# A change to a kernel

A Trainium2 kernel in Tile for eight cores. Each change is traced through the code before it is run; then its result is given, and at the end why.

## The inputs

From the reference program:

~~~python
D_MODEL = 2048
BATCH = 1
SEQ = 1024
DEPTH = 1
DEC_BATCH = 1
DEC_SEQ = 512
PAST_LEN = 128
N_META = 16
MIX_WIDTH = D_MODEL
F_GROUPS = 4
F_GROUP_DIM = 128
F_WIDTH = F_GROUPS * F_GROUP_DIM
MLA_HEADS = 8
Q_LORA = 768
KV_LORA = 512
QK_NOPE = 128
QK_ROPE = 64
V_HEAD = 128
MLA_WIDTH = MLA_HEADS * V_HEAD
ROPE_THETA = 10000.0
DIFF_HEADS = 4
DIFF_QK = 64
DIFF_V = 2 * DIFF_QK
DIFF_WIDTH = DIFF_HEADS * DIFF_V
REL_BUCKETS = 32
REL_MAX_DIST = 128
Q_BLOCK = 128
NORM_EPS = 1e-6
IN_SIZES = [F_WIDTH, Q_LORA, KV_LORA, QK_ROPE,
            DIFF_HEADS * 2 * DIFF_QK, DIFF_HEADS * 2 * DIFF_QK, DIFF_WIDTH, MIX_WIDTH]
IN_WIDTH = sum(IN_SIZES)
IN_SPLITS = [int(v) for v in np.cumsum(IN_SIZES[:-1])]
kernel_name = 'hybrid_fnet_mla_diffattn_encoder'
_drawn_inputs = setup_float32
def setup_float32(seed: int = 0) -> dict:
    key = jax.random.key(0)
    ks = jax.random.split(key, 20)
    nrm = jax.random.normal
    f32 = jnp.float32
    return {
        'x_prompt': nrm(ks[0], (BATCH, SEQ, D_MODEL), f32),
        'x_sample': nrm(ks[1], (DEC_BATCH, DEC_SEQ, D_MODEL), f32),
        'meta_tokens': nrm(ks[2], (N_META, D_MODEL), f32),
        'rel_bias': 0.1 * nrm(ks[3], (REL_BUCKETS, DIFF_HEADS), f32),
        'final_norm': 1.0 + 0.01 * nrm(ks[4], (D_MODEL,), f32),
        'norm_w': 1.0 + 0.01 * nrm(ks[5], (DEPTH, D_MODEL), f32),
        'w_in': nrm(ks[6], (DEPTH, D_MODEL, IN_WIDTH), f32) * D_MODEL ** -0.5,
        'w_fmix': nrm(ks[7], (DEPTH, F_GROUPS, F_GROUP_DIM, F_GROUP_DIM), f32) * F_GROUP_DIM ** -0.5,
        'q_norm': 1.0 + 0.01 * nrm(ks[8], (DEPTH, Q_LORA), f32),
        'w_uq': nrm(ks[9], (DEPTH, Q_LORA, MLA_HEADS * (QK_NOPE + QK_ROPE)), f32) * Q_LORA ** -0.5,
        'kv_norm': 1.0 + 0.01 * nrm(ks[10], (DEPTH, KV_LORA), f32),
        'w_ukv': nrm(ks[11], (DEPTH, KV_LORA, MLA_HEADS * (QK_NOPE + V_HEAD)), f32) * KV_LORA ** -0.5,
        'lam_q1': 0.1 * nrm(ks[12], (DEPTH, DIFF_QK), f32),
        'lam_k1': 0.1 * nrm(ks[13], (DEPTH, DIFF_QK), f32),
        'lam_q2': 0.1 * nrm(ks[14], (DEPTH, DIFF_QK), f32),
        'lam_k2': 0.1 * nrm(ks[15], (DEPTH, DIFF_QK), f32),
        'diff_norm': 1.0 + 0.01 * nrm(ks[16], (DEPTH, DIFF_V), f32),
        'w_o': nrm(ks[17], (DEPTH, MIX_WIDTH, D_MODEL), f32) * MIX_WIDTH ** -0.5,
    }
def setup_float32(seed=0):
    import zlib
    import numpy as np
    out = dict(_drawn_inputs(seed))
    spreads = {}
    factors = {'rel_bias': 12.562,
     'final_norm': 187.014,
     'norm_w': 8.0,
     'q_norm': 28.314,
     'kv_norm': 30.299,
     'lam_q1': 3.529,
     'lam_q2': 200.0,
     'diff_norm': 200.0}
    for name, (base, spread) in spreads.items():
        noise = np.random.default_rng([zlib.crc32(name.encode()), seed]).standard_normal(out[name].shape)
        drawn = base * np.exp(spread * noise) if base else spread * noise
        out[name] = __import__('jax').numpy.asarray(drawn.astype(out[name].dtype))
    for name, factor in factors.items():
        out[name] = (out[name] * factor).astype(out[name].dtype)
    return out
def setup_inputs():
    return {k: jnp.asarray(v).astype(jnp.bfloat16) for k, v in setup_float32(0).items()}
~~~

## The kernel

This version passes the check below. Parts that the changes do not touch are left out, as marked.

~~~python
import numpy as np
import concourse.bass as bass
import concourse.tile as tile
from concourse import mybir
BF = mybir.dt.bfloat16
F16 = mybir.dt.float16
F32 = mybir.dt.float32
I32 = mybir.dt.int32
ACT = mybir.ActivationFunctionType
OP = mybir.AluOpType
AX = mybir.AxisListType
GROUPS = [list(range(8))]
C8 = ("core_a", "core_b", "hbm")
NP_, NS_ = 1040, 528
OFF = 1100
FLEN = 2304
QSCALE = 1.0 / np.sqrt(192.0)
def input_shard_spec():
    return {
        "x_prompt": (None, C8, None),
        "x_sample": (None, C8, None),
        "w_uq": (None, None, C8),
        "w_ukv": (None, None, C8),
        "rel_bias": (None, ("core_a", "core_b")),
        "w_fmix": (None, ("core_a", "core_b"), None, None),
    }
def _bucket(rel):
    n = np.abs(rel)
    large = 8 + sum((n >= t).astype(np.int64) for t in (12, 16, 23, 32, 46, 64, 91))
    return (rel > 0) * 16 + np.where(n < 8, n, large)
def _rope(pos):
    inv = np.float32(10000.0) ** (-np.arange(0, 64, 2, dtype=np.float32) / np.float32(64))
    ang = (pos.astype(np.float32)[:, None] * inv[None, :]).astype(np.float32)
    c, s = np.cos(ang).T, np.sin(ang).T
    return np.concatenate([c, c, -s, s], 0)
def _seq_table(n, nt, tiles):
    t = np.arange(1, nt + 1)
    pos = np.concatenate([np.arange(16, n), np.arange(16)])
    ang = 2 * np.pi * ((pos[:, None] * t[None, :]) % n) / n
    sc = 0.5 / np.sqrt(n)
    out = np.zeros((2, tiles * 128, nt), np.float32)
    out[0, :n] = np.cos(ang) * sc
    out[1, :n] = -np.sin(ang) * sc
    return out.reshape(2 * tiles, 128, nt).astype(np.float16)
# ... lines 45 to 77 left out
def kernel(tc, ins, outs):
    nc = tc.nc
    V, S, PE, G = nc.vector, nc.scalar, nc.tensor, nc.gpsimd
    pid = nc.sync.partition_id()
    par = pid % 2
    C = {n: nc.inline_tensor(a, name="c_" + n) for n, a in _consts().items()}
    w_in = ins["w_in"][0].rearrange("(k p) c -> p k c", p=128)
    frow = nc.dram_tensor("frow_scratch", [1, FLEN], F16)
    with tc.sbuf_pool(name="sb", bufs=1) as sb, tc.psum_pool(name="ps", bufs=2) as ps, tc.manual_schedule():
        cur = {}
        def at(base):
            cur["o"] = base
        def T(name, shape, dt, bufs=1, tag=None, offset=None):
            size = int(np.prod(shape[1:])) * {BF: 2, F16: 2, F32: 4, I32: 4}[dt]
            size = (size + 31) // 32 * 32
            o = cur["o"] if offset is None else offset
            t = sb.tile(shape, dt, name=name, offset=o, bufs=bufs, **({"tag": tag} if tag else {}))
            if offset is None:
                cur["o"] = o + size * bufs
            return t
        def pS(dt=F32):
            return ps.tile([128, 1024], F32, name="pS", tag="S")
        flip = [0]
        def pXT(tag, dt=F32):
            return ps.tile([128, 512 if dt == F32 else 1024], dt, name="p" + tag + str(dt)[-3:], tag=tag, bufs=1)
        def pT(dt=F32):
            flip[0] ^= 1
            return pXT("XT"[flip[0]], dt)
        def pA(dt=F32):
            return ps.tile([128, 512 if dt == F32 else 1024], dt, name="pA" + str(dt)[-3:], tag="A")
        def dep(ins, on):
            tc.add_manual_dep(ins.ins, on.ins.name, mybir.DependencyInfo(mybir.DependencyClass.Sync, mybir.DependencyReason.DATA))
# ... lines 110 to 112 left out
        callP = T("callP", [128, 8, 11, 128], F16)
        rcvfg = T("rcvfg", [128, 8, 3, 2, 64], BF)
        NJ = [64, 64, 32, 32]
        rcvmd = [T(f"rcvmd{i}", [128, 8, 2, 64], BF) for i in range(2)]
        rcvd = T("rcvd", [128, 8, 64], BF)
        rcvm = [T(f"rcvm{i}", [128, 8, 32], BF) for i in range(2)]
        WOWN = cur["o"]
        wv = T("wv", [128, 16, 130], BF)
        wqk = T("wqk", [128, 16, 128], BF)
# ... lines 122 to 124 left out
        RA = cur["o"]
        PERS = RA + 65536
# ... lines 127 to 130 left out
        identb = T("identb", [128, 128], BF)
        onesb = T("onesb", [128, 128], BF)
# ... lines 133 to 138 left out
        gD = T("gD", [128, 1], F32)
# ... lines 140 to 149 left out
        krS = T("krS", [128, 8, 64], F16)
        krP = T("krP", [128, 8, 128], F16)
        fgsrc = T("fgsrc", [128, 8, 3, 2, 64], BF)
        TBP = T("TBP", [128, 1872], BF)
        TBS0 = cur["o"]
        TBS = T("TBS", [128, 912], BF)
        NSM = 32
# ... lines 157 to 159 left out
        def sm():
            nsm[0] += 1
            return sb.tile([128, 4], F32, name=f"sm{nsm[0]}", tag="small", bufs=NSM, offset=cur_small)
# ... lines 163 to 168 left out
        CSQ = cur["o"]
# ... lines 170 to 173 left out
        NWC = 6
        WCOFF = cur["o"]
# ... lines 176 to 186 left out
        HP = T("HP", [128, 1872], F16, offset=ohoff)
        HS = T("HS", [128, 912], F16, offset=ohoff + 3744)
# ... lines 189 to 195 left out
        SY = nc.sync
        def load_wc(k):
            t = sb.tile([128, 1408], BF, name=f"wc{k}", tag="wc", bufs=NWC, offset=WCOFF)
            d = nc.sync.dma_start(out=t[:, 0:1344], in_=w_in[:, k, 512:1856])
            wc.append(t)
            return d
# ... lines 202 to 208 left out
        G.memset(mh[:], -0.5)
        def rsqrt(v, y, sc, eps):
            G.tensor_scalar(y, v, sc, eps, OP.mult, OP.add)
            G.tensor_tensor(y, y, mh[:, 0:1].to_broadcast(list(y.shape)), OP.pow)
            return y
# ... lines 214 to 224 left out
        for x, np_, lo, dg in ((xa, 80, 0, diag[0]), (xb, 128, 80, diag[1])):
# ... lines 226 to 238 left out
        def kcopy(k, E_):
            E_.tensor_copy(wc[k][:, 1344:1376], wc[k][:, 1312:1344])
            E_.tensor_copy(wc[k][:, 1376:1408], wc[k][:, 1280:1312])
# ... lines 242 to 252 left out
        cc = b1.__enter__()
        def gather(cc, i, out, in_, pat="R p k f -> S p R k f"):
            inc = cc.remote_dma_broadcast_einops(out, in_, remote_sem=cc.sems[i], repeat=pat)
            tr = cc.last_trigger
            cc.wait_inc(cc.sems[i], inc, acquire=[out])
            return tr
        def a2a(cc, i, out, in_, pat):
            inc = cc.remote_dma_broadcast_einops(out, in_, remote_sem=cc.sems[i], rearrange=pat)
            cc.wait_inc(cc.sems[i], inc, acquire=[out])
        def gather2(i, out, lo):
            tr, inc = [], 0
            for z in range(2):
                ks = slice(z * 8, z * 8 + 8)
                inc += cc.remote_dma_broadcast_einops(out[:, :, ks, :], hown[:, ks, lo:lo + 64], remote_sem=cc.sems[i], repeat="R p k f -> S p R k f")
                tr.append(cc.last_trigger)
            cc.wait_inc(cc.sems[i], inc, acquire=[out])
            return tr[0]
        gather2(0, hall[0][:], 0)
# ... lines 271 to 296 left out
        def bias1():
            for n in range(5):
                w = min(512, FLEN - n * 512)
                p = pA()
                PE.matmul(p[0:1, 0:w], rb[:], oh[:, n * 512:n * 512 + w], start=True, stop=True)
                S.copy(oh[0:1, n * 512:n * 512 + w], p[0:1, 0:w])
            nc.sync.dma_start(out=frow[:], in_=oh[0:1, :])
            for tl, wd, w0, st in ((HP, 1872, 848, 128), (HS, 912, 400, 64)):
                for hf in range(2):
                    nc.sync.dma_start(out=tl[hf * 64:(hf + 1) * 64, :], in_=bass.AP(frt, OFF - w0 - 63 - st * hf, [[1, 64], [1, wd]]))
        def table(dst, src, rv, a, b, copy):
            p = pS()
            for n in range(a, b, 512):
                w = min(512, b - n)
                PE.matmul(p[:, n - a:n - a + w], rv[:], src[:, n:n + w], start=True, stop=True)
            copy(dst[:, a:b], p[:, 0:b - a])
# ... lines 313 to 317 left out
        def cslot(j):
            b = banks[j // 2]
            return b[:, (j % 2) * 208:(j % 2) * 208 + 208]
        def cstep(k):
            if k >= 4:
                kcopy(k, G)
            for j in range(11):
                PE.matmul(cslot(j), wc[k][:, j * 128:(j + 1) * 128], hown[:, k, :],
                          start=(k == 0 and j % 2 == 0), stop=(k == 15), skip_group_check=True)
        th_off = RA
        nat = lambda c: slice(None) if c == 0 else slice((c - 1) * 64, c * 64)
        def gate(p, out, views):
            t = sb.tile([128, 512], F32, name="th_", tag="th", bufs=2, offset=th_off)
            S.activation(t[:], p[:, :], ACT.Tanh, scale=0.5)
            for o_, i_ in views:
                V.scalar_tensor_tensor(o_(out), i_(t[:]), 1.0, i_(p[:, :]), OP.add, OP.mult)
        def col(w, c):
            p = pA()
            for k in range(16):
                PE.matmul(p[:, :], w[:, k, :], hall[c][:, :, k, :], start=(k == 0), stop=(k == 15))
            return p
        def r8(a):
            return a.rearrange("p (r j) -> p r j", r=8)
        def qviews(c):
            if c < 2:
                return [(lambda a: a, lambda a: a)]
            return [(lambda a, h=h: a[:, h * 256:(h + 1) * 256].rearrange("p (r j) -> p r j", r=8),
                     lambda a, h=h: a.rearrange("p (r j) -> p r j", r=8)[:, :, h * 32:(h + 1) * 32]) for h in range(2)]
        def col_qk(c, p=None):
            p = p or col(wqk, c)
            for o_, i_ in qviews(c):
                S.activation(o_(qk[c][:]), i_(p[:, :]), ACT.Copy, scale=0.125)
            kd = kdS if c == 0 else kdP
            V.tensor_copy(r8(kd[0:64, 16:])[:, :, nat(c)], r8(p[64:128, :]))
# ... lines 352 to 357 left out
        def fold_u():
            V.scalar_tensor_tensor(wuF[:, :, 1:64], wu[:, :, 127:64:-1], coef[:, 2:3], wu[:, :, 1:64], OP.mult, OP.add)
            V.tensor_copy(wuF[:, :, 0:1], wu[:, :, 0:1])
        def r4(a):
            return a.rearrange("p (r j) -> p r j", r=4)
        def col_u(c):
            p = pA()
            for k in range(16):
                for h in range(2):
                    PE.matmul(p[h * 64:(h + 1) * 64, 0:256], wuF[:, k, 0:64], hall[c][:, 4 * h:4 * h + 4, k, :], start=(k == 0), stop=(k == 15))
            S.copy(r4((uS if c == 0 else uP)[:])[:, :, nat(c)], r4(p[:, 0:256]))
        def col_gm(c):
            gate(col(wgm, c), gm[c][:], qviews(c))
        def col_gfd(c):
            gate(col(wgfd, c), fgsrc[:, :, c, 1, :], [(lambda a: a, r8)])
# ... lines 373 to 414 left out
        for lo, hi, dst in ((0, 64, cS), (80, 208, cP), (64, 80, cM)):
# ... lines 416 to 464 left out
        col_gfd(2)
        def vd_tiles(dst, slot, lts):
            p = pT()
            for t, (a0, r0, a1, r1) in enumerate(lts):
                for k in range(16):
                    PE.matmul(p[0:64, t * 129:(t + 1) * 129], a0[:, r0, k, :], wv[:, k, 0:129], start=(k == 0), stop=(k == 15))
                    PE.matmul(p[64:128, t * 129:(t + 1) * 129], a1[:, r1, k, :], wv[:, k, 0:129], start=(k == 0), stop=(k == 15))
            pv = p[:, 0:258].rearrange("p (a b) -> p a b", a=2)
            S.copy(dst, pv[:, :, 0:128])
            V.tensor_copy(u64[:, slot:slot + 2].unsqueeze(2), pv[:, :, 128:129])
        def vd_P(n):
            vd_tiles(vdP[:, 2 * n:2 * n + 2, :], 4 + 2 * n, [(hall[1], t, hall[2], t) for t in (2 * n, 2 * n + 1)])
# ... lines 477 to 481 left out
        sgn = coef[:, 2:3]
        def outer(dst, np_, slot, n):
            G.tensor_tensor(dst, u64[0:np_, slot:slot + n].unsqueeze(2).to_broadcast([np_, n, 128]), a64b[0:np_, :].unsqueeze(1).to_broadcast([np_, n, 128]), OP.mult)
        def fx(a):
# ... lines 486 to 504 left out
        def seq_S():
            p = pT()
            for t in range(5):
                PE.matmul(p[:, 0:264], xfS[:, t, :] if t < 4 else xfM[:], tabS[:, t, :], start=(t == 0), stop=(t == 4))
            S.copy(yfP[:, 0:249], p[:, 15:264])
            V.tensor_scalar(yfP[:, 249:512], p[:, 262::-1], sgn, None, OP.mult)
            G.tensor_copy(fgsrc[:, :, 0, 0, :], r8(yfP[:, 0:512]))
        def seq_P():
            p = pS()
            for t in range(9):
                lt = xfP[:, t, :] if t < 8 else xfM[:]
                PE.matmul(p[:, 0:512], lt, tabP[:, t, 0:512], start=(t == 0), stop=(t == 8))
                PE.matmul(p[:, 512:520], lt, tabP[:, t, 512:520], start=(t == 0), stop=(t == 8))
            S.copy(yfQ[:, 0:505], p[:, 15:520])
            V.tensor_scalar(yfQ[:, 505:1024], p[:, 518::-1], sgn, None, OP.mult)
            G.tensor_copy(fgsrc[:, :, 1:3, 0, :], yfQ[:].rearrange("p (r c j) -> p r c j", r=8, c=2))
            a2a(cc, 5, rcvfg[:].rearrange("p r c k j -> p r (c k j)"), fgsrc[:].rearrange("p r c k j -> p r (c k j)"), "R p S f -> S p R f")
# ... lines 522 to 528 left out
        def load_wo(z):
            w_ = T("wo_a" if z == 0 else "wo_b", [128, 8, 2048], BF, offset=RA + 32768 * z)
            for k in range(0, 8, 2):
                nc.sync.dma_start(out=w_[:, k:k + 2, :], in_=wo_d[:, 8 * z + k:8 * z + k + 2, :])
            wo.append(w_)
        wo = []
        def vd_S(h):
            vd_tiles(vdS[:, 2 * h:2 * h + 2, :], 2 * h, [(hall[0], 2 * t, hall[0], 2 * t + 1) for t in (2 * h, 2 * h + 1)])
# ... lines 537 to 543 left out
        HH = T("HH", [128, 1584], F16, offset=ohoff)
        rev4 = T("rev4", [128, 128], F16, offset=ohoff + 3200)
        nc.sync.dma_start(out=rev4[:], in_=C["rev4"][:])
        for r in range(4):
            nc.sync.dma_start(out=HH[r * 32:(r + 1) * 32, :], in_=bass.AP(frt, OFF - 624 - 31 - 128 * r, [[1, 32], [1, 1584]]))
        at(0)
        qn = [T(f"qn{c}", [128, 512], F16) for c in range(3)]
        qr = [T(f"qr{c}", [128, 512], F16) for c in range(3)]
        knS = T("knS", [128, 512], F16)
        vS = T("vS", [128, 4, 128], F16)
        knM = T("knM", [128, 16], F16)
        vM = T("vM", [128, 128], F16)
        knP = T("knP", [128, 1024], F16)
        vP = T("vP", [128, 8, 128], F16)
        TBH = T("TBH", [128, 1584], BF)
        assert cur["o"] <= 16384
        G.memset(vM[:], 0.0)
        def meta_kv():
            p = pA()
            for k in range(4):
                PE.matmul(p[:, 0:16], wkvF[:, k, 0:128], cM[:, 6 + k, :], start=(k == 0), stop=(k == 3))
            S.copy(knM[:], p[:, 0:16])
            p = pA()
            for k in range(4):
                PE.matmul(p[0:16, 0:128], cM[:, 6 + k, :], wkvF[:, k, 128:256], start=(k == 0), stop=(k == 3))
            S.copy(vM[0:16, :], p[0:16, 0:128])
# ... lines 570 to 586 left out
        def kS_up():
            p = pT()
            for k in range(4):
                PE.matmul(p[:, :], wkvF[:, k, 0:128], callS[:, :, 6 + k, :], start=(k == 0), stop=(k == 3))
            V.tensor_copy(knS[:], p[:, :])
            G.tensor_copy(krS[:], callS[:, :, 10, :])
        def vS_up():
            p = pT()
            for t in range(4):
                for k in range(4):
                    for e in range(2):
                        PE.matmul(p[e * 64:(e + 1) * 64, t * 128:(t + 1) * 128], callS[:, 2 * t + e, 6 + k, :], wkvF[:, k, 128:256], start=(k == 0), stop=(k == 3))
            V.tensor_copy(vS[:].rearrange("p a b -> p (a b)"), p[:, :])
        def kP_up(n):
            p = pT()
            for k in range(4):
                PE.matmul(p[:, :], wkvF[:, k, 0:128], callP[:, 4 * n:4 * n + 4, 6 + k, :], start=(k == 0), stop=(k == 3))
            S.copy(knP[:, n * 512:(n + 1) * 512], p[:, :])
        def vP_up(h):
            p = pT()
            for t in range(4):
                for k in range(4):
                    PE.matmul(p[:, t * 128:(t + 1) * 128], callP[:, 4 * h + t, 6 + k, :], wkvF[:, k, 128:256], start=(k == 0), stop=(k == 3))
            V.tensor_copy(vP[:, 4 * h:4 * h + 4, :].rearrange("p a b -> p (a b)"), p[:, :])
        def pb_zero():
            for b in Pb:
                G.memset(b[:, 1040:1152], 0.0)
        def krP_up():
            G.tensor_copy(krP[:], callP[:, :, 10, :])
# ... lines 616 to 622 left out
        at(49152)
        PBS0 = cur["o"]
        PbS = [T(f"PbS{i}", [128, 640], F16) for i in range(3)]
        SMO = cur["o"]
        at(SMO + 2560)
        mdsrc = [T(f"mdsrc{i}", [128, 8, 2, NJ[i]], BF) for i in range(2)]
        assert cur["o"] <= 60416
        at(60416)
        dsrc = T("dsrc", [128, 8, 64], BF)
        msrc = [T(f"msrc{i}", [128, 8, 32], BF) for i in range(2)]
        ZT0 = cur["o"]
        zt = T("zt", [128, 1024], F32)
        og = T("og", [128, 1024], BF)
        XRES0 = cur["o"]
        xres = T("xres", [128, 1024], BF)
        gfn = T("gfn", [128, 1024], BF)
        YK0 = cur["o"]
        at(YK0 + 512)
        DSUM0 = cur["o"]
        at(DSUM0 + 512)
        dsq = T("dsq", [128, 4, 64], BF)
        dg = T("dg", [128, 256], F16)
        dva = T("dva", [128, 4], F32)
        dvb = T("dvb", [128, 4], F32)
        DS2 = cur["o"]
        LATE = DS2 + 1024
# ... lines 649 to 654 left out
        ogall = [T(f"ogall{i}", [128, 8, 1024], BF) for i in range(2)]
# ... lines 656 to 659 left out
        def wb(ch, i):
            return 400 - 128 * i if ch == 0 else 848 - 256 * i if ch == 1 else 624 - 64 - 32 * (ch - 2) - 512 * i
        TBs = [TBS, TBP, TBH, TBH]
        def qsl(ch, i):
            o = 256 * (ch - 2) if ch >= 2 else 0
            return min(ch, 2), slice(o + i * 128, o + (i + 1) * 128)
        MO = [0, 512, 1024, 1280]
        def attend_meta(ch):
            SEQ = ch == 0
            kd, TB = (kdS if SEQ else kdP), TBs[ch]
            ni = NJ[ch] // 16
            pm = pT()
            for i in range(ni):
                c, qs = qsl(ch, i)
                PE.matmul(pm[:, i * 16:(i + 1) * 16], qn[c][:, qs], knM[:], start=True, stop=False)
                PE.matmul(pm[:, i * 16:(i + 1) * 16], qr[c][:, qs], cM[:, 10, :], start=False, stop=True)
            for i in range(ni):
                c, qs = qsl(ch, i)
                PE.matmul(pm[:, 64 + i * 16:64 + (i + 1) * 16], qk[c][:, qs], kd[:, 0:16], start=True, stop=True)
            smm = sb.tile([128, ni, 16], F32, name=f"smm{ch}", offset=SMO + MO[ch])
            smd = sb.tile([128, ni, 16], F32, name=f"smd{ch}", offset=SMO + MO[ch] + 64 * ni)
            V.tensor_copy(smm[:].rearrange("p a b -> p (a b)"), pm[:, 0:16 * ni])
            for i in range(ni):
                V.tensor_tensor(smd[:, i, :], pm[:, 64 + i * 16:64 + (i + 1) * 16], TB[:, wb(ch, i) - 16:wb(ch, i)], OP.add)
            mm = T(f"mm{ch}", [128, ni], F32, offset=SMO + 2304 + 64 * ch)
            md = T(f"md{ch}", [128, ni], F32, offset=SMO + 2336 + 64 * ch)
            V.tensor_reduce(mm[:], smm[:], AX.X, OP.max)
            V.tensor_reduce(md[:], smd[:], AX.X, OP.max)
            meta[ch] = ((smm, mm), (smd, md))
        class Unit:
            pass
        units = []
        order = [(ch, i, kind) for ch in range(2) for i in range(4) for kind in range(2)]
        order += [(ch, i, kind) for kind in (1, 0) for ch in (2, 3) for i in range(2)]
        nk = [0, 0]
        for ch, i, kind in order:
            u = Unit()
            u.ch, u.i, u.kind, u.n = ch, i, kind, len(units)
# ... lines 698 to 703 left out
        def st_scores(u):
# ... lines 705 to 709 left out
            P_ = u.P = (PbS if u.SEQ else Pb)[u.n % 3]
# ... lines 711 to 719 left out
            else:
# ... lines 721 to 724 left out
                TB = TBs[ch]
# ... lines 726 to 730 left out
        def st_exp(u):
            nx, ls, nm = u.nx, u.ls, u.nm
            if u.kind == 1:
                S.activation(u.P[:, 0:nx + 16], u.src, ACT.Exp, bias=nm[:, 0:1], accum_out=ls[:, 2:3])
            else:
                S.activation(u.P[:, 0:nx], u.src, ACT.Exp, bias=nm[:, 0:1], accum_out=ls[:, 0:1])
                S.activation(u.P[:, nx:nx + 16], u.smet[:, u.i, :], ACT.Exp, bias=nm[:, 0:1], accum_out=ls[:, 1:2])
        held = [False]
        def st_trA(u):
            PT = u.PT = PTt[u.n % 2]
            n1 = min(5, u.nt + 1)
            pt = pXT("T", F16)
            for t in range(n1):
                PE.transpose(pt[:, t * 128:(t + 1) * 128], u.P[:, t * 128:(t + 1) * 128], ident[:])
            V.tensor_copy(PT[:, 0:n1, :].rearrange("p a b -> p (a b)"), pt[:, 0:n1 * 128])
            u.rl = rl = sm()
            if u.kind == 0:
                V.tensor_scalar(u.ls[:, 2:3], u.ls[:, 0:1], u.ls[:, 1:2], 2.0, OP.add, OP.mult)
            V.reciprocal(rl[:, 0:1], u.ls[:, 2:3])
        def st_trB(u):
            if u.nt + 1 > 5:
                pt = pA(F16)
                for t in range(5, 9):
                    PE.transpose(pt[:, (t - 5) * 128:(t - 4) * 128], u.P[:, t * 128:(t + 1) * 128], ident[:])
                S.copy(u.PT[:, 5:9, :].rearrange("p a b -> p (a b)"), pt[:, 0:512])
        def st_av(u):
            po = pA()
            if u.kind == 0:
                vx, vm = (vS if u.SEQ else vP), vM
            else:
                vx, vm = (vdS if u.SEQ else vdP), vdM
            for t in range(u.nt + 1):
                PE.matmul(po[:, 0:128], u.PT[:, t, :], vx[:, t, :] if t < u.nt else vm[:], start=(t == 0), stop=(t == u.nt))
            u.osb = osb = sb.tile([128, 128], BF, name=f"osb{u.kind}", tag="osb", bufs=3, offset=SMO + 1536)
            S.activation(osb[:], po[:, 0:128], ACT.Copy, scale=u.rl[:, 0:1])
        def st_out(u):
            pt2 = pA(BF)
            PE.transpose(pt2[:, 0:128], u.osb[:], identb[:])
            rr = 128 // NJ[u.ch]
            rs_ = slice(rr * u.i, rr * (u.i + 1))
            if u.ch < 2:
                dst = mdsrc[u.ch][:, rs_, u.kind, :]
            elif u.kind == 0:
                dst = msrc[u.ch - 2][:, rs_, :]
            else:
                dst = dsrc[:, rs_, 32 * (u.ch - 2):32 * (u.ch - 1)]
            pv = pt2[:, 0:128].rearrange("p (r j) -> p r j", r=rr)
            c, qs = qsl(u.ch, u.i)
            if u.kind == 0:
                u.last = V.tensor_tensor(dst, pv, gm[c][:, qs].rearrange("p (r j) -> p r j", r=rr), OP.mult)
            else:
                u.last = S.activation(dst, pv, ACT.Copy, scale=lamt[:, 3:4])
        eps_d = 1e-5
        pj = {}
        at(LATE)
        ykf = T("ykf", [128, 3, 4, 64], BF)
        gfn4 = T("gfn4", [128, 512], BF)
        pair4 = T("pair4", [128, 128], F32)
        assert cur["o"] <= 82944
        xr = [xres, T("xr1", [128, 1024], BF, offset=PBS0), T("xr2", [128, 512], BF, offset=PBS0 + 2048), T("xr3", [128, 512], BF, offset=XRES0)]
        ogs = [og, og, T("og2", [128, 512], BF, offset=TBS0), T("og3", [128, 512], BF, offset=XRES0 + 1024)]
        zts = [zt, zt, T("zt2", [128, 512], F32, offset=ZT0), T("zt3", [128, 512], F32, offset=ZT0 + 2048)]
        def load_gf():
            for hf in range(2):
                nc.sync.dma_start(out=gfn[hf * 64:(hf + 1) * 64, :], in_=bass.AP(fnap.tensor, hf * 1024, [[0, 64], [1, 1024]]))
            for g in range(4):
                nc.sync.dma_start(out=gfn4[g * 32:(g + 1) * 32, :], in_=bass.AP(fnap.tensor, g * 512, [[0, 32], [1, 512]]))
            nc.sync.dma_start(out=pair4[:], in_=C["pair4"][:])
        def load_x(ch):
            nj = NJ[ch]
            w = 16 * nj
            src = ins["x_sample"][0] if ch == 0 else ins["x_prompt"][0, 0:64] if ch == 1 else ins["x_prompt"][0, 32 * ch:32 * ch + 32]
            for g in range(128 // nj):
                nc.sync.dma_start(out=xr[ch][g * nj:(g + 1) * nj, :], in_=src[:, g * w:(g + 1) * w])
        def pj_fnet(ch):
            dsum = T(f"dsum{ch}", [128, 4, 64], F32, offset=DS2)
            G.tensor_tensor(dsum[:], rcvfg[:, 0::2, ch, 0, :], rcvfg[:, 1::2, ch, 0, :], OP.add)
            G.tensor_tensor(ykf[0:64, ch, :, :], dsum[0:64], rcvfg[0:64, 0::2, ch, 1, :], OP.mult)
            G.tensor_tensor(ykf[64:128, ch, :, :], dsum[64:128], rcvfg[64:128, 1::2, ch, 1, :], OP.mult)
        def dview(c):
            return rcvd[:, :, :] if c == 2 else rcvmd[c][:, :, 1, :]
        def pj_prep(c):
            rm = dview(c)
            ds2 = pj[c, "d"] = sb.tile([128, 4, 64], F32, name=f"ds2_{c}", offset=DS2)
            steps.append(lambda: V.tensor_tensor(ds2[:], rm[:, 0::2, :], rm[:, 1::2, :], OP.add))
            steps.append(lambda: V.tensor_tensor(dsq[:], ds2[:], ds2[:], OP.mult))
        def pj_norm(c):
            pq = pA()
            df = dsq[:].rearrange("p a b -> p (a b)")
            for g in range(2):
                PE.matmul(pq[:, g:g + 1], df[:, g * 128:(g + 1) * 128], onesb[:, 0:1], start=True, stop=True)
            V.tensor_copy(dva[:, 0:2], pq[:, 0:2])
            y = rsqrt(dva[:, 0:2], dvb[:, 0:2], 1.0 / 128, 1e-5)
            for g in range(2):
                steps.append(lambda g=g: V.tensor_scalar(dg[:, g * 128:(g + 1) * 128], ident[:], y[:, g:g + 1], None, OP.mult))
        def pj_norm2(c):
            pr = pA()
            PE.matmul(pr[:, 0:256], onesb[:], dg[:], start=True, stop=True)
            ds2 = pj[c, "d"]
            d2 = ds2[:].rearrange("p a b -> p (a b)")
            ykd = pj[c, "yk"] = T(f"ykd{c}", [128, 4, 64], BF, offset=YK0)
            g = rcvfg[:, :, c, 1, :]
            steps.append(lambda: V.scalar_tensor_tensor(d2, d2, gD[:, 0:1], pr[:, 0:256], OP.mult, OP.mult))
            steps.append(lambda: V.tensor_tensor(ykd[0:64], ds2[0:64], g[0:64, 1::2, :], OP.mult))
            steps.append(lambda: V.tensor_tensor(ykd[64:128], ds2[64:128], g[64:128, 0::2, :], OP.mult))
        steps = []
        def step(n=1):
            for _ in range(n):
                if steps:
                    steps.pop(0)()
        def pj_mm(ch, half, ks, last=False):
            nj = NJ[ch]
            w = 16 * nj
            first = (ch, half) not in pj
            if first:
                pj[ch, half] = pXT("X")
                held[0] = True
            p = pj[ch, half]
            hs = slice(32 * (ch - 2), 32 * (ch - 1)) if ch >= 2 else slice(0, 64)
            c = min(ch, 2)
            for i, k in enumerate(ks):
                if k < 4:
                    lt = ykf[:, c, k, hs]
                elif k < 12:
                    lt = rcvmd[ch][:, k - 4, 0, :] if ch < 2 else rcvm[ch - 2][:, k - 4, :]
                else:
                    lt = pj[c, "yk"][:, k - 12, hs]
                wt = wo[k // 8][:, k % 8, :]
                for g in range(128 // nj):
                    PE.matmul(p[g * nj:(g + 1) * nj, :], lt, wt[:, g * w + half * 512:g * w + (half + 1) * 512],
                              start=(first and i == 0), stop=(last and i == len(ks) - 1), **({"tile_position": (0, g * nj)} if nj == 32 else {}))
        def pj_zt(ch, half=0):
            p = pj[ch, half]
            held[0] = False
            if half == 0:
                pj[ch, "ss"] = T(f"ss{ch}", [128, 4], F32, offset=DSUM0 + 32 * ch)
            ss = pj[ch, "ss"]
            sl = slice(half * 512, (half + 1) * 512)
            V.tensor_tensor(zts[ch][:, sl], p[:, :], xr[ch][:, sl], OP.add)
            S.activation(ogs[ch][:, sl], zts[ch][:, sl], ACT.Square, accum_out=ss[:, half:half + 1])
        def pj_fin(ch):
            ss = pj[ch, "ss"]
            v1, a1, a2 = (T(f"fin{ch}{x}", [128, 4], F32, offset=DSUM0 + 128 + 96 * ch + 32 * x) for x in range(3))
            pq = pA()
            m = NJ[ch] // 32
            PE.matmul(pq[:, 0:m], (pairM if ch < 2 else pair4)[:], ss[:, 0:m], start=True, stop=True)
            S.copy(v1[:, 2:2 + m], pq[:, 0:m])
            if m == 2:
                G.tensor_tensor(v1[:, 2:3], v1[:, 2:3], v1[:, 3:4], OP.add)
            rz = rsqrt(v1[:, 2:3], a1[:, 0:1], 1.0 / 2048, 1e-6)
            pj[ch, "rz"] = rz
        def pj_og(ch):
            V.scalar_tensor_tensor(ogs[ch][:], zts[ch][:], pj[ch, "rz"], (gfn if ch < 2 else gfn4)[:], OP.mult, OP.mult)
        def pj_send(ch, sem):
            gather(cc, sem, ogall[ch][:], ogs[ch][:], "R p f -> S p R f")
        def pj_store(ch, after=None):
            nj = NJ[ch]
            w = 16 * nj
            for g in range(128 // nj):
                src = ogall[ch][g * nj:(g + 1) * nj, :, :]
                if ch == 0:
                    dst = outs[1][0].rearrange("(r j) d -> j r d", r=8)
                elif ch == 1:
                    dst = outs[0][0].rearrange("(r c j) d -> c j r d", r=8, c=2)[0]
                else:
                    dst = outs[0][0].rearrange("(r c j) d -> c j r d", r=8, c=4)[ch]
                d = nc.sync.dma_start(out=dst[:, :, g * w:(g + 1) * w], in_=src)
                if after is not None:
                    dep(d, after)
        MDP = "R p S k f -> S p R k f"
        b2 = None
        N = len(units)
        plan = {}
        def enter_b2():
            nonlocal b2, cc
            b1.__exit__(None, None, None)
            b2 = tc.collective(replica_groups=GROUPS, shared_outs=[r[:] for r in rcvmd + [rcvd] + rcvm] + [ogall[0][:], ogall[1][:]], sems=7)
            cc = b2.__enter__()
        def at_iter(n, f, *a):
            plan.setdefault(n, []).append(lambda: f(*a))
        early = {}
        def filler(n, f, *a):
            early.setdefault(n, []).append(lambda: f(*a))
# ... lines 914 to 939 left out
        for ch in range(3):
# ... lines 941 to 943 left out
        at_iter(13, pj_mm, 0, 0, range(4, 12))
        at_iter(14, pj_norm2, 0)
        at_iter(14, pj_mm, 0, 0, range(0, 4))
        at_iter(16, pj_mm, 0, 0, range(12, 16), True)
        at_iter(16, pj_zt, 0, 0)
        at_iter(17, pj_mm, 0, 1, range(0, 8))
        at_iter(18, pj_mm, 0, 1, range(8, 16), True)
        at_iter(18, pj_zt, 0, 1)
        at_iter(19, load_x, 3)
        at_iter(19, pj_fin, 0)
        at_iter(19, pj_prep, 1)
        at_iter(20, pj_og, 0)
        at_iter(20, pj_send, 0, 5)
        at_iter(20, pj_norm, 1)
        at_iter(20, pj_mm, 1, 0, range(4, 12))
        at_iter(21, pj_norm2, 1)
        at_iter(21, pj_mm, 1, 0, range(0, 4))
        at_iter(22, pj_mm, 1, 0, range(12, 16), True)
        at_iter(22, pj_zt, 1, 0)
        at_iter(23, pj_mm, 1, 1, range(0, 8))
        at_iter(24, pj_prep, 2)
        at_iter(24, pj_mm, 1, 1, range(8, 16), True)
        at_iter(24, pj_zt, 1, 1)
        at_iter(25, pj_norm, 2)
        at_iter(25, pj_mm, 2, 0, range(0, 4))
        at_iter(25, pj_fin, 1)
        at_iter(26, pj_norm2, 2)
        at_iter(26, pj_og, 1)
        at_iter(26, pj_send, 1, 6)
        sends = {7: (0, rcvmd[0], mdsrc[0]), 15: (1, rcvmd[1], mdsrc[1]), 19: (2, rcvd, dsrc), 21: (3, rcvm[0], msrc[0]), 23: (4, rcvm[1], msrc[1])}
        attend_meta(0)
        for n in range(N + 3):
            if n < N:
# ... lines 977 to 991 left out
            if 0 <= n - 3 < N:
                u = units[n - 3]
                st_out(u)
                if u.n in sends:
                    i, r_, m_ = sends[u.n]
                    a2a(cc, i, r_[:], m_[:], MDP if i < 2 else "R p S f -> S p R f")
                    if u.n == 19:
                        pj_store(0, u.last)
            if n >= N:
                step(3)
                for f in plan.get(n, []):
                    f()
        pj_store(1, units[-1].last)
        step(20)
        pj_mm(2, 0, range(4, 12))
        pj_mm(2, 0, range(12, 16), True)
        pj_zt(2)
        pj_mm(3, 0, range(0, 4))
        pj_mm(3, 0, range(12, 16))
        pj_fin(2)
        b2.__exit__(None, None, None)
        pj_og(2)
        pj_mm(3, 0, range(4, 12), True)
        ogall += [T(f"ogall{i}", [128, 8, 512], BF, offset=16384 + 8192 * (i - 2)) for i in (2, 3)]
        with tc.collective(replica_groups=GROUPS, shared_outs=[ogall[2][:], ogall[3][:]], sems=2) as c4:
            cc = c4
            pj_send(2, 0)
            pj_store(2)
            pj_zt(3)
            pj_fin(3)
            pj_og(3)
            pj_send(3, 1)
            pj_store(3)
~~~

## The check

Each version is built for the chip and then run in the instruction-level simulator with its race detector on. The run must end, and the outputs must be finite and agree with the reference within bounds. A version can fail by a data race, a semaphore race, a deadlock, NaN or inf, wrong values, a read of memory that it has not written, or a refusal by the build. The simulator fills memory that was never written with NaN and refuses most reads of bytes that still belong to an earlier tile. Tile gives a tile its slot at its first write; tiles of one tag take their slots in the order in which the code first writes them, while other ready work may be reordered; a deadlock over slots is found when the kernel is built.

## Change 1, to the kernel above

~~~diff
--- before.py
+++ after.py
@@ -113,9 +113,9 @@
         callP = T("callP", [128, 8, 11, 128], F16)
         rcvfg = T("rcvfg", [128, 8, 3, 2, 64], BF)
         NJ = [64, 64, 32, 32]
-        rcvmd = [T(f"rcvmd{i}", [128, 8, 2, 64], BF) for i in range(2)]
-        rcvd = T("rcvd", [128, 8, 64], BF)
-        rcvm = [T(f"rcvm{i}", [128, 8, 32], BF) for i in range(2)]
+        rcvmd = [T(f"rcvmd{i}", [128, 8, 2, NJ[i]], BF) for i in range(3)]
+        rcvd3 = T("rcvd3", [128, 8, 32], BF)
+        rcvm3 = T("rcvm3", [128, 8, 32], BF)
         WOWN = cur["o"]
         wv = T("wv", [128, 16, 130], BF)
         wqk = T("wqk", [128, 16, 128], BF)
@@ -150,6 +150,7 @@
         krS = T("krS", [128, 8, 64], F16)
         krP = T("krP", [128, 8, 128], F16)
         fgsrc = T("fgsrc", [128, 8, 3, 2, 64], BF)
+        TBP0 = cur["o"]
         TBP = T("TBP", [128, 1872], BF)
         TBS0 = cur["o"]
         TBS = T("TBS", [128, 912], BF)
@@ -547,10 +548,11 @@
         for r in range(4):
             nc.sync.dma_start(out=HH[r * 32:(r + 1) * 32, :], in_=bass.AP(frt, OFF - 624 - 31 - 128 * r, [[1, 32], [1, 1584]]))
         at(0)
-        qn = [T(f"qn{c}", [128, 512], F16) for c in range(3)]
-        qr = [T(f"qr{c}", [128, 512], F16) for c in range(3)]
+        qn, qr = [T("qn0", [128, 512], F16)], [T("qr0", [128, 512], F16)]
         knS = T("knS", [128, 512], F16)
         vS = T("vS", [128, 4, 128], F16)
+        qn += [T(f"qn{c}", [128, 512], F16) for c in (1, 2)]
+        qr += [T(f"qr{c}", [128, 512], F16) for c in (1, 2)]
         knM = T("knM", [128, 16], F16)
         vM = T("vM", [128, 128], F16)
         knP = T("knP", [128, 1024], F16)
@@ -623,13 +625,15 @@
         at(49152)
         PBS0 = cur["o"]
         PbS = [T(f"PbS{i}", [128, 640], F16) for i in range(3)]
-        SMO = cur["o"]
+        SMO = PBS0 + 4096
         at(SMO + 2560)
+        MDS0 = cur["o"]
         mdsrc = [T(f"mdsrc{i}", [128, 8, 2, NJ[i]], BF) for i in range(2)]
         assert cur["o"] <= 60416
         at(60416)
-        dsrc = T("dsrc", [128, 8, 64], BF)
-        msrc = [T(f"msrc{i}", [128, 8, 32], BF) for i in range(2)]
+        mdsrc += [T("mdsrc2", [128, 8, 2, 32], BF)]
+        dsrc3 = T("dsrc3", [128, 8, 32], BF)
+        msrc3 = T("msrc3", [128, 8, 32], BF)
         ZT0 = cur["o"]
         zt = T("zt", [128, 1024], F32)
         og = T("og", [128, 1024], BF)
@@ -640,7 +644,7 @@
         at(YK0 + 512)
         DSUM0 = cur["o"]
         at(DSUM0 + 512)
-        dsq = T("dsq", [128, 4, 64], BF)
+        dsq = T("dsq", [128, 256], BF)
         dg = T("dg", [128, 256], F16)
         dva = T("dva", [128, 4], F32)
         dvb = T("dvb", [128, 4], F32)
@@ -690,7 +694,7 @@
             pass
         units = []
         order = [(ch, i, kind) for ch in range(2) for i in range(4) for kind in range(2)]
-        order += [(ch, i, kind) for kind in (1, 0) for ch in (2, 3) for i in range(2)]
+        order += [(ch, i, kind) for ch in (2, 3) for kind in (1, 0) for i in range(2)]
         nk = [0, 0]
         for ch, i, kind in order:
             u = Unit()
@@ -735,7 +739,6 @@
             else:
                 S.activation(u.P[:, 0:nx], u.src, ACT.Exp, bias=nm[:, 0:1], accum_out=ls[:, 0:1])
                 S.activation(u.P[:, nx:nx + 16], u.smet[:, u.i, :], ACT.Exp, bias=nm[:, 0:1], accum_out=ls[:, 1:2])
-        held = [False]
         def st_trA(u):
             PT = u.PT = PTt[u.n % 2]
             n1 = min(5, u.nt + 1)
@@ -768,12 +771,10 @@
             PE.transpose(pt2[:, 0:128], u.osb[:], identb[:])
             rr = 128 // NJ[u.ch]
             rs_ = slice(rr * u.i, rr * (u.i + 1))
-            if u.ch < 2:
+            if u.ch < 3:
                 dst = mdsrc[u.ch][:, rs_, u.kind, :]
-            elif u.kind == 0:
-                dst = msrc[u.ch - 2][:, rs_, :]
             else:
-                dst = dsrc[:, rs_, 32 * (u.ch - 2):32 * (u.ch - 1)]
+                dst = (msrc3 if u.kind == 0 else dsrc3)[:, rs_, :]
             pv = pt2[:, 0:128].rearrange("p (r j) -> p r j", r=rr)
             c, qs = qsl(u.ch, u.i)
             if u.kind == 0:
@@ -786,10 +787,9 @@
         ykf = T("ykf", [128, 3, 4, 64], BF)
         gfn4 = T("gfn4", [128, 512], BF)
         pair4 = T("pair4", [128, 128], F32)
-        assert cur["o"] <= 82944
-        xr = [xres, T("xr1", [128, 1024], BF, offset=PBS0), T("xr2", [128, 512], BF, offset=PBS0 + 2048), T("xr3", [128, 512], BF, offset=XRES0)]
-        ogs = [og, og, T("og2", [128, 512], BF, offset=TBS0), T("og3", [128, 512], BF, offset=XRES0 + 1024)]
-        zts = [zt, zt, T("zt2", [128, 512], F32, offset=ZT0), T("zt3", [128, 512], F32, offset=ZT0 + 2048)]
+        xr = [xres, T("xr1", [128, 1024], BF), T("xr2", [128, 512], BF), T("xr3", [128, 512], BF, offset=XRES0)]
+        ogs = [og, og, T("og2", [128, 512], BF, offset=TBP0 + 4096), T("og3", [128, 512], BF, offset=XRES0 + 1024)]
+        assert cur["o"] <= 82944, cur["o"]
         def load_gf():
             for hf in range(2):
                 nc.sync.dma_start(out=gfn[hf * 64:(hf + 1) * 64, :], in_=bass.AP(fnap.tensor, hf * 1024, [[0, 64], [1, 1024]]))
@@ -808,29 +808,30 @@
             G.tensor_tensor(ykf[0:64, ch, :, :], dsum[0:64], rcvfg[0:64, 0::2, ch, 1, :], OP.mult)
             G.tensor_tensor(ykf[64:128, ch, :, :], dsum[64:128], rcvfg[64:128, 1::2, ch, 1, :], OP.mult)
         def dview(c):
-            return rcvd[:, :, :] if c == 2 else rcvmd[c][:, :, 1, :]
+            return rcvd3[:, :, :] if c == 3 else rcvmd[c][:, :, 1, :]
         def pj_prep(c):
-            rm = dview(c)
-            ds2 = pj[c, "d"] = sb.tile([128, 4, 64], F32, name=f"ds2_{c}", offset=DS2)
+            rm, nj = dview(c), NJ[c]
+            ds2 = pj[c, "d"] = sb.tile([128, 4, nj], F32, name=f"ds2_{c}", offset=DS2 + (512 if c == 3 else 0))
             steps.append(lambda: V.tensor_tensor(ds2[:], rm[:, 0::2, :], rm[:, 1::2, :], OP.add))
-            steps.append(lambda: V.tensor_tensor(dsq[:], ds2[:], ds2[:], OP.mult))
+            steps.append(lambda: V.tensor_tensor(dsq[:, 0:4 * nj], ds2[:].rearrange("p a b -> p (a b)"), ds2[:].rearrange("p a b -> p (a b)"), OP.mult))
         def pj_norm(c):
-            pq = pA()
-            df = dsq[:].rearrange("p a b -> p (a b)")
-            for g in range(2):
-                PE.matmul(pq[:, g:g + 1], df[:, g * 128:(g + 1) * 128], onesb[:, 0:1], start=True, stop=True)
-            V.tensor_copy(dva[:, 0:2], pq[:, 0:2])
-            y = rsqrt(dva[:, 0:2], dvb[:, 0:2], 1.0 / 128, 1e-5)
-            for g in range(2):
+            pq = pXT("T")
+            m = NJ[c] // 32
+            for g in range(m):
+                PE.matmul(pq[:, g:g + 1], dsq[:, g * 128:(g + 1) * 128], onesb[:, 0:1], start=True, stop=True)
+            V.tensor_copy(dva[:, 0:m], pq[:, 0:m])
+            y = rsqrt(dva[:, 0:m], dvb[:, 0:m], 1.0 / 128, 1e-5)
+            for g in range(m):
                 steps.append(lambda g=g: V.tensor_scalar(dg[:, g * 128:(g + 1) * 128], ident[:], y[:, g:g + 1], None, OP.mult))
         def pj_norm2(c):
-            pr = pA()
-            PE.matmul(pr[:, 0:256], onesb[:], dg[:], start=True, stop=True)
+            pr = pXT("T")
+            nj = NJ[c]
+            PE.matmul(pr[:, 0:4 * nj], onesb[:], dg[:, 0:4 * nj], start=True, stop=True)
             ds2 = pj[c, "d"]
             d2 = ds2[:].rearrange("p a b -> p (a b)")
-            ykd = pj[c, "yk"] = T(f"ykd{c}", [128, 4, 64], BF, offset=YK0)
-            g = rcvfg[:, :, c, 1, :]
-            steps.append(lambda: V.scalar_tensor_tensor(d2, d2, gD[:, 0:1], pr[:, 0:256], OP.mult, OP.mult))
+            ykd = pj[c, "yk"] = T(f"ykd{c}", [128, 4, nj], BF, offset=YK0 + (256 if c == 3 else 0))
+            g = rcvfg[:, :, c, 1, :] if c < 2 else rcvfg[:, :, 2, 1, 32 * (c - 2):32 * (c - 1)]
+            V.scalar_tensor_tensor(d2, d2, gD[:, 0:1], pr[:, 0:4 * nj], OP.mult, OP.mult)
             steps.append(lambda: V.tensor_tensor(ykd[0:64], ds2[0:64], g[0:64, 1::2, :], OP.mult))
             steps.append(lambda: V.tensor_tensor(ykd[64:128], ds2[64:128], g[64:128, 0::2, :], OP.mult))
         steps = []
@@ -843,31 +844,35 @@
             w = 16 * nj
             first = (ch, half) not in pj
             if first:
-                pj[ch, half] = pXT("X")
-                held[0] = True
+                pj[ch, half] = pS()[:, 0:512] if ch == 3 else pXT("X")
             p = pj[ch, half]
             hs = slice(32 * (ch - 2), 32 * (ch - 1)) if ch >= 2 else slice(0, 64)
             c = min(ch, 2)
+            if first and ch >= 2:
+                PE.matmul(p[:, :], identb[:], xr[ch][:], start=True, stop=False)
+                first = False
             for i, k in enumerate(ks):
                 if k < 4:
                     lt = ykf[:, c, k, hs]
                 elif k < 12:
-                    lt = rcvmd[ch][:, k - 4, 0, :] if ch < 2 else rcvm[ch - 2][:, k - 4, :]
+                    lt = rcvmd[ch][:, k - 4, 0, :] if ch < 3 else rcvm3[:, k - 4, :]
                 else:
-                    lt = pj[c, "yk"][:, k - 12, hs]
+                    lt = pj[ch, "yk"][:, k - 12, :]
                 wt = wo[k // 8][:, k % 8, :]
                 for g in range(128 // nj):
                     PE.matmul(p[g * nj:(g + 1) * nj, :], lt, wt[:, g * w + half * 512:g * w + (half + 1) * 512],
                               start=(first and i == 0), stop=(last and i == len(ks) - 1), **({"tile_position": (0, g * nj)} if nj == 32 else {}))
         def pj_zt(ch, half=0):
             p = pj[ch, half]
-            held[0] = False
             if half == 0:
                 pj[ch, "ss"] = T(f"ss{ch}", [128, 4], F32, offset=DSUM0 + 32 * ch)
             ss = pj[ch, "ss"]
             sl = slice(half * 512, (half + 1) * 512)
-            V.tensor_tensor(zts[ch][:, sl], p[:, :], xr[ch][:, sl], OP.add)
-            S.activation(ogs[ch][:, sl], zts[ch][:, sl], ACT.Square, accum_out=ss[:, half:half + 1])
+            src = p[:, :]
+            if ch < 2:
+                src = zt[:, sl]
+                V.tensor_tensor(src, p[:, :], xr[ch][:, sl], OP.add)
+            S.activation(ogs[ch][:, sl], src, ACT.Square, accum_out=ss[:, half:half + 1])
         def pj_fin(ch):
             ss = pj[ch, "ss"]
             v1, a1, a2 = (T(f"fin{ch}{x}", [128, 4], F32, offset=DSUM0 + 128 + 96 * ch + 32 * x) for x in range(3))
@@ -879,22 +884,32 @@
                 G.tensor_tensor(v1[:, 2:3], v1[:, 2:3], v1[:, 3:4], OP.add)
             rz = rsqrt(v1[:, 2:3], a1[:, 0:1], 1.0 / 2048, 1e-6)
             pj[ch, "rz"] = rz
-        def pj_og(ch):
-            V.scalar_tensor_tensor(ogs[ch][:], zts[ch][:], pj[ch, "rz"], (gfn if ch < 2 else gfn4)[:], OP.mult, OP.mult)
-        def pj_send(ch, sem):
-            gather(cc, sem, ogall[ch][:], ogs[ch][:], "R p f -> S p R f")
-        def pj_store(ch, after=None):
+        def pj_og(ch, z=None):
+            if z is None:
+                V.scalar_tensor_tensor(ogs[ch][:], zt[:], pj[ch, "rz"], gfn[:], OP.mult, OP.mult)
+                return
+            sl = slice(z * 256, (z + 1) * 256)
+            V.scalar_tensor_tensor(ogs[ch][:, sl], pj[ch, 0][:, sl], pj[ch, "rz"], gfn4[:, sl], OP.mult, OP.mult)
+        def pj_send(ch, sem, z=None):
+            if z is None:
+                gather(cc, sem, ogall[ch][:], ogs[ch][:], "R p f -> S p R f")
+            else:
+                gather(cc, sem, ogall[ch][z][:], ogs[ch][:, z * 256:(z + 1) * 256], "R p f -> S p R f")
+        def pj_store(ch, after=None, z=None):
             nj = NJ[ch]
             w = 16 * nj
             for g in range(128 // nj):
-                src = ogall[ch][g * nj:(g + 1) * nj, :, :]
+                gs = slice(g * nj, (g + 1) * nj)
                 if ch == 0:
                     dst = outs[1][0].rearrange("(r j) d -> j r d", r=8)
                 elif ch == 1:
                     dst = outs[0][0].rearrange("(r c j) d -> c j r d", r=8, c=2)[0]
                 else:
                     dst = outs[0][0].rearrange("(r c j) d -> c j r d", r=8, c=4)[ch]
-                d = nc.sync.dma_start(out=dst[:, :, g * w:(g + 1) * w], in_=src)
+                if z is None:
+                    d = nc.sync.dma_start(out=dst[:, :, g * w:(g + 1) * w], in_=ogall[ch][gs, :, :])
+                else:
+                    d = nc.sync.dma_start(out=dst[:, :, g * w + z * 256:g * w + (z + 1) * 256], in_=ogall[ch][z][gs, :, :])
                 if after is not None:
                     dep(d, after)
         MDP = "R p S k f -> S p R k f"
@@ -904,7 +919,14 @@
         def enter_b2():
             nonlocal b2, cc
             b1.__exit__(None, None, None)
-            b2 = tc.collective(replica_groups=GROUPS, shared_outs=[r[:] for r in rcvmd + [rcvd] + rcvm] + [ogall[0][:], ogall[1][:]], sems=7)
+            b2 = tc.collective(replica_groups=GROUPS, shared_outs=[rcvmd[0][:], rcvmd[1][:], ogall[0][:]], sems=3)
+            cc = b2.__enter__()
+        def enter_b3():
+            nonlocal b2, cc
+            b2.__exit__(None, None, None)
+            for ch, offs in ((2, (0, PBS0)), (3, (MDS0, TBP0))):
+                ogall.append([T(f"ogall{ch}{z}", [128, 8, 256], BF, offset=offs[z]) for z in range(2)])
+            b2 = tc.collective(replica_groups=GROUPS, shared_outs=[rcvmd[2][:], rcvd3[:], rcvm3[:], ogall[1][:]] + [ogall[ch][z][:] for ch in (2, 3) for z in range(2)], sems=8)
             cc = b2.__enter__()
         def at_iter(n, f, *a):
             plan.setdefault(n, []).append(lambda: f(*a))
@@ -944,33 +966,35 @@
         at_iter(13, pj_mm, 0, 0, range(4, 12))
         at_iter(14, pj_norm2, 0)
         at_iter(14, pj_mm, 0, 0, range(0, 4))
-        at_iter(16, pj_mm, 0, 0, range(12, 16), True)
-        at_iter(16, pj_zt, 0, 0)
-        at_iter(17, pj_mm, 0, 1, range(0, 8))
-        at_iter(18, pj_mm, 0, 1, range(8, 16), True)
-        at_iter(18, pj_zt, 0, 1)
-        at_iter(19, load_x, 3)
-        at_iter(19, pj_fin, 0)
+        at_iter(15, pj_mm, 0, 0, range(12, 16), True)
+        at_iter(15, pj_zt, 0, 0)
+        at_iter(16, pj_mm, 0, 1, range(0, 8))
+        at_iter(17, pj_mm, 0, 1, range(8, 16), True)
+        at_iter(17, pj_zt, 0, 1)
+        at_iter(18, load_x, 3)
+        at_iter(18, pj_fin, 0)
+        at_iter(19, pj_og, 0)
+        at_iter(19, pj_send, 0, 2)
         at_iter(19, pj_prep, 1)
-        at_iter(20, pj_og, 0)
-        at_iter(20, pj_send, 0, 5)
         at_iter(20, pj_norm, 1)
         at_iter(20, pj_mm, 1, 0, range(4, 12))
+        at_iter(21, enter_b3)
         at_iter(21, pj_norm2, 1)
         at_iter(21, pj_mm, 1, 0, range(0, 4))
         at_iter(22, pj_mm, 1, 0, range(12, 16), True)
         at_iter(22, pj_zt, 1, 0)
-        at_iter(23, pj_mm, 1, 1, range(0, 8))
+        at_iter(23, pj_mm, 1, 1, range(0, 16), True)
+        at_iter(23, pj_zt, 1, 1)
         at_iter(24, pj_prep, 2)
-        at_iter(24, pj_mm, 1, 1, range(8, 16), True)
-        at_iter(24, pj_zt, 1, 1)
+        at_iter(24, pj_mm, 2, 0, range(0, 4))
+        at_iter(24, pj_fin, 1)
         at_iter(25, pj_norm, 2)
-        at_iter(25, pj_mm, 2, 0, range(0, 4))
-        at_iter(25, pj_fin, 1)
+        at_iter(25, pj_og, 1)
+        at_iter(25, pj_send, 1, 3)
+        at_iter(25, pj_mm, 2, 0, range(4, 12))
         at_iter(26, pj_norm2, 2)
-        at_iter(26, pj_og, 1)
-        at_iter(26, pj_send, 1, 6)
-        sends = {7: (0, rcvmd[0], mdsrc[0]), 15: (1, rcvmd[1], mdsrc[1]), 19: (2, rcvd, dsrc), 21: (3, rcvm[0], msrc[0]), 23: (4, rcvm[1], msrc[1])}
+        at_iter(26, pj_prep, 3)
+        sends = {7: (0, rcvmd[0], mdsrc[0]), 15: (1, rcvmd[1], mdsrc[1]), 19: (0, rcvmd[2], mdsrc[2]), 21: (1, rcvd3, dsrc3), 23: (2, rcvm3, msrc3)}
         attend_meta(0)
         for n in range(N + 3):
             if n < N:
@@ -994,31 +1018,35 @@
                 st_out(u)
                 if u.n in sends:
                     i, r_, m_ = sends[u.n]
-                    a2a(cc, i, r_[:], m_[:], MDP if i < 2 else "R p S f -> S p R f")
+                    a2a(cc, i, r_[:], m_[:], MDP if u.n < 20 else "R p S f -> S p R f")
                     if u.n == 19:
                         pj_store(0, u.last)
             if n >= N:
                 step(3)
                 for f in plan.get(n, []):
                     f()
-        pj_store(1, units[-1].last)
         step(20)
-        pj_mm(2, 0, range(4, 12))
         pj_mm(2, 0, range(12, 16), True)
         pj_zt(2)
+        pj_store(1, units[-1].last)
+        pj_norm(3)
+        step(20)
         pj_mm(3, 0, range(0, 4))
+        pj_fin(2)
+        for z in range(2):
+            pj_og(2, z)
+            pj_send(2, 4 + z, z)
+        pj_norm2(3)
+        step(20)
+        for z in range(2):
+            pj_store(2, None, z)
         pj_mm(3, 0, range(12, 16))
-        pj_fin(2)
+        pj_mm(3, 0, range(4, 12), True)
+        pj_zt(3)
+        pj_fin(3)
+        for z in range(2):
+            pj_og(3, z)
+            pj_send(3, 6 + z, z)
+        for z in range(2):
+            pj_store(3, None, z)
         b2.__exit__(None, None, None)
-        pj_og(2)
-        pj_mm(3, 0, range(4, 12), True)
-        ogall += [T(f"ogall{i}", [128, 8, 512], BF, offset=16384 + 8192 * (i - 2)) for i in (2, 3)]
-        with tc.collective(replica_groups=GROUPS, shared_outs=[ogall[2][:], ogall[3][:]], sems=2) as c4:
-            cc = c4
-            pj_send(2, 0)
-            pj_store(2)
-            pj_zt(3)
-            pj_fin(3)
-            pj_og(3)
-            pj_send(3, 1)
-            pj_store(3)
~~~

### Trace

1. The hunks, in order.
   - Receive buffers: `rcvmd` gets a third entry, and `rcvd3`/`rcvm3` replace `rcvd`/`rcvm`.
   - `TBP0` is named. The order of qn, qr, knS and vS changes.
   - `SMO = PBS0 + 4096`, `MDS0` is named, and `mdsrc[2]`, `dsrc3`, `msrc3` appear. `dsq` becomes flat.
   - The unit order for ch 2 and 3 changes, `held` is removed, and `st_out` gets new destinations.
   - xr1, xr2 and og2 move; zt2 and zt3 vanish.
   - `pj_prep`, `pj_norm` and `pj_norm2` work per ch.
   - `pj_mm` adds x by an identity matmul, and ch 3 uses tag S. `pj_zt`, `pj_og`, `pj_send` and `pj_store` handle quarters z.
   - b2 has 3 semaphores. b3 is new, with 8.
   - The plan, the sends and the tail are reordered.

2. Receive sizes. Old: 2·2048 + 1024 + 2·512 = 6144 bytes. New: 2048 + 2048 + 8·2·32·2 = 1024, then 512 + 512, again 6144. `WOWN` stays where it was.

3. Late space, in bytes. From 60416: mdsrc2 1024, dsrc3 512, msrc3 512 give ZT0 = 62464. zt gives 66560, og 68608, xres 70656, gfn 72704 = YK0. DSUM0 = 73216, then 73728. dsq 74240, dg 74752, dva and dvb 74816 = DS2. LATE = 75840. ykf 77376, gfn4 78400, pair4 78912, xr1 80960, xr2 81984. The assert allows 82944. In the SMO block, 49152 + 4096 + 2560 = 55808 = MDS0, plus 4096 is 59904, under 60416.

4. Do the new ogall pieces (8·256·2 = 4096 bytes each) land on live data?
   - Offset 0 to 4096 now holds exactly qn0, qr0, knS and vS (4·1024). All serve ch 0 only, units 0 to 7.
   - PBS0 to +4096 covers PbS (3840 bytes), also ch 0 only. xr1 and xr2 have left it, and SMO begins at its end.
   - MDS0 to +4096 is mdsrc0 and mdsrc1, whose sends fall at n = 10 and 18 in b2.
   - TBP0 to +4096 is TBP (3744) and 352 bytes of TBS, last needed by ch 1, unit 15. og2 takes +4096 to +5120, inside TBS's end at +5568.
   
   `enter_b3` runs at 21, first does `b2.__exit__`, then lists all four pieces in `shared_outs`. Listing them closes remote writes arriving early.

5. Unit order: 16, 17 are ch 2 kind 1; 18, 19 ch 2 kind 0; 20, 21 ch 3 kind 1; 22, 23 ch 3 kind 0. `sends` at 19, 21 and 23 send mdsrc[2], dsrc3, msrc3, each fully written by then. For ch 2, rr = 4, so i = 0, 1 fills rows 0:4 and 4:8 of `[128, 8, 2, 32]`. `MDP if u.n < 20` matches the shapes.

6. Which semaphores? b2: 0 at n=10, 1 at n=18, 2 at iteration 19; `sems=3` suffices. b3: 0 at n=22 (after `enter_b3` at 21), 1 at n=24, 3 at iteration 25, 2 at n=26, then 4, 5, 6, 7. No index serves two transfers in one collective.

7. Does a deferred step come too late? `pj_norm2` now has two deferred steps instead of three. Ch 0: norm2 at 14, its ykd read at 15, formerly 16. The number popped per early iteration is in unseen lines. Yet the passing version needed all three of ch 1's steps popped between plan 21 and plan 22, so two fit one gap if the rate is uniform. Ch 2: prep at 24 adds two, `step(3)` at 25 pops them before norm, norm adds one (m=1), `step(3)` at 26 pops it before norm2. Prep 3's two and ch 2's ykd pair run in `step(20)` before `pj_mm(2, 0, range(12, 16), True)`. Ch 3: norm, `step(20)`, norm2, `step(20)`, then blocks 12 to 15. Each producer precedes its reader.

8. Scratch overlaps. ds2_2 is DS2 to +512 and ds2_3 +512 to +1024. ykd2 is YK0 to +256, ykd3 the next 256. ykd1's last reader is iteration 23, before ykd2 is written. dsq for ch 3 is written after norm(2) has read it. dg for ch 3 follows norm2(2)'s matmul in the code. With nj = 32 the flattened length is 128, so one sum column, one diagonal and `pr[:, 0:128]` agree.

9. PSUM. pS is two banks by two, A two, X and T one each: eight. Could tag T stick? In `pj_norm` the T tile is drained by the next `V.tensor_copy`; in `pj_norm2` the reader of `pr` is now immediate, so nothing deferred holds T when `st_trA` asks again. X: ch 0 holds 13–15 and 16–17, ch 1 20–22 and 23, ch 2 from 24 through `pj_og(2, 1)`. No printed X or pT request follows 24, because ch 3 takes `pS()` after all scores. Whether an unseen `attend_meta` call falls at 16 or 17 is not shown.

10. Accumulation in ch 2. The identity matmul has `start=True` over 128 partitions and 512 columns, one bank. The Trainium skill's PSUM page says this clears the bank in all four quadrants and sets its bits on what it writes. `first = False` then makes every tile matmul add: p = x + product, for 32-partition groups at `(0, g*32)`. K is 128 throughout, so no differing row tiles meet in the bank. The group check might dislike a start over 128 partitions continued by 32; the printed code does not define it.

11. Is xr[2] loaded before 24? Its load is in omitted lines. The printed plan continues in iteration order from 13 without it, which points to an earlier load. xr[3] loads at 18 into XRES0, after `pj_zt(0, 1)` at 17 read xres; its reader is in the tail. og3 at XRES0+1024 does not touch it.

12. Operands. `pj_og(2, z)` has one PSUM tensor input, gfn4 in SBUF and a [P,1] scalar: legal under the skill's PSUM rule of at most one PSUM tensor input. `pj_zt` squares from PSUM on ScalarE, and `rz` depends on that, so the two engines do not read the bank together. The junk squares in ogs[2] are overwritten by `pj_og` before each send. The two halves send columns 0:256 and 256:512, and `pj_store` writes at `g*w + z*256` with w = 512, covering the row exactly. fin3 ends at DSUM0 + 128 + 288 + 96 = DSUM0 + 512.

13. `held` is set in the old code but no printed line reads it. A hidden reader would be a build failure, and none is shown.

14. Weighing: no printed line yields a certain fault. The riskiest new access is the peers' write of ogall pieces over qn0–vS, PbS, mdsrc and TBP; it is closed by the `shared_outs` list at iteration 21, after all their users. What remains is the unseen X requests and the group check. The forecast is a pass.

Verdict before the run: it passes the check (chance of passing: 77 in 100).

### Result

The version passed the check.

## Why change 1 passed

A near version deadlocked:

~~~text
concourse.bass_interp.DeadlockException: Deadlock detected!
Tile pTt32_3069 (needed by I-3070, InstMatmult from kernel.py::829) is waiting for a slot of tag 'T' of pool 'ps' (bufs=1); all of that tag's slots are held by pTt32_3037.
If the tiles on a line above must be live at the same time, raise bufs= for their tag or give some of them another tag.
Core 0, ins I-3072, InstTensorScalarPtr from kernel.py::834 deadlocked waiting for instruction I-3070, InstMatmult from kernel.py::829 to complete in instruction I-3072
Core 0, ins I-3073, InstTensorTensor from kernel.py::835 deadlocked waiting for instruction I-3072, InstTensorScalarPtr from kernel.py::834 to complete in instruction I-3073
[cut]
~~~

From that version to this one:

~~~diff
--- before.py
+++ after.py
@@ -845,5 +845,5 @@
             first = (ch, half) not in pj
             if first:
-                pj[ch, half] = pXT("T" if ch == 3 else "X")
+                pj[ch, half] = pS()[:, 0:512] if ch == 3 else pXT("X")
             p = pj[ch, half]
             hs = slice(32 * (ch - 2), 32 * (ch - 1)) if ch >= 2 else slice(0, 64)
~~~

The easiest place to break is the tail, where channel 3's accumulator stays open across `pj_norm2(3)`. `pj_mm(3, 0, range(0, 4))` opens it. Its blocks 12 to 15 read the `ykd` that `pj_norm2(3)` produces, and it is read until `pj_og(3, 1)`. `pj_norm2` itself asks for `pr = pXT("T")`, a tag with `bufs=1`.

The line that keeps this right is `pj[ch, half] = pS()[:, 0:512] if ch == 3 else pXT("X")`. Tag S has two slots. The scores are done by then and no later printed line asks for one. X is still held by channel 2 until `pj_og(2, 1)`, and T stays free for `pr`.

The near version differs only there, with `pXT("T" if ch == 3 else "X")`. Its message says `pTt32_3069`, needed by matmul I-3070, waits for tag T's only slot, held by `pTt32_3037`. By the diff's line numbers, line 829 is the matmul into `pr` in `pj_norm2`, so the first is `pr`. The second is channel 3's accumulator, the only T tile still open at that point of the tail. I-3072 and I-3073 fit `V.scalar_tensor_tensor(d2, ...)` and the first `ykd` product. The accumulator cannot be released without `ykd`, and `ykd` cannot be made without the slot. The slot rule is in the message and the `bufs=1` of `pXT`.

On a chip. No chip run of this version is shown, and a pass in the simulator leaves that open.

The trace in hindsight. The forecast was right. Step 9 decided it: it shows `pr` drained at once and channel 3 on `pS()`. It does not say that an accumulator on T would block `pj_norm2(3)`; step 14 ranks the ogall overlays first.
Step 1 is false: "`pj_zt`, `pj_og`, `pj_send` and `pj_store` handle quarters z". `pj_zt` takes no z, and z takes two values of 256 out of 512 columns, so halves.
Steps 7, 9, 11 and 13 rested partly on left-out lines: the early pop rate, later X requests, the load of `xr[2]`, a hidden reader of `held`. The pass settles these for the checker, and step 10's doubt about a 128-partition start continued by 32-partition matmuls.

To carry over. When an accumulator that stays open across other stages gets a PSUM tag, list every tile request of that tag before its last reader. If a stage that feeds the accumulator asks for the same tag and all its slots are held by tiles that cannot be released without that stage, the kernel deadlocks.
